# A change to a kernel

A Trainium2 kernel in Tile. Each change is traced through the code before it is run; then its result is given, and at the end why.

## The inputs

From the reference program:

~~~python
D_MODEL = 1024
BATCH = 1
SEQ = 512
DEPTH = 1
CONV_WIDTH = 512
CONV_KERNEL = 31
N_HEADS = 8
QK_NOPE_DIM = 64
QK_ROPE_DIM = 32
V_HEAD_DIM = 64
Q_LORA_RANK = 384
KV_LORA_RANK = 256
ROPE_THETA = 10000.0
Q_BLOCK = 128
QK_HEAD_DIM = QK_NOPE_DIM + QK_ROPE_DIM
MLA_WIDTH = N_HEADS * V_HEAD_DIM
D_FF = 2816
FFN_KERNEL = 3
N_BRANCHES = 2
NORM_EPS = 1e-6
IN_SPLITS = (2 * CONV_WIDTH, Q_LORA_RANK, KV_LORA_RANK, QK_ROPE_DIM, N_BRANCHES * D_MODEL)
D_IN = 2 * CONV_WIDTH + Q_LORA_RANK + KV_LORA_RANK + QK_ROPE_DIM + N_BRANCHES * D_MODEL
ATT_HEADS = 8
ATT_HEAD_DIM = 128
KV_LATENT = 256
IDX_HEADS = 8
IDX_DIM = 64
TOPK_MAX = 256
ATT_SCALE = ATT_HEAD_DIM ** -0.5
INDEX_SCALE = (IDX_HEADS ** -0.5) * (IDX_DIM ** -0.5)
DN_HEADS = 8
DN_DK = 128
DN_DV = 128
CONV_WIDTH_2 = 4
CHUNK = 64
N_GROUPS = 4
EXPERTS_PER_GROUP = 8
N_EXPERTS = N_GROUPS * EXPERTS_PER_GROUP
EXPERT_TOPK = 2
EXPERT_FF = 512
MOE_BLOCK = 128
LN_EPS = 1e-5
RMS_EPS = 1e-6
N_IN = sum(COL_SIZES)
def setup_inputs(seed=0):
    out = dict(first_inputs(seed))
    for name, value in second_inputs(seed + 1).items():
        if name != "x":
            out[name + "_2"] = value
    return out
def setup_inputs(seed=0):
    import zlib
    import numpy as np
    out = dict(_drawn_inputs(seed))
    spreads = {}
    factors = {'norm1_g': 4.662,
     'conv_dw_b': 3.056,
     'conv_ln_g': 4.217,
     'conv_ln_b': 4.872,
     'b_conv_out': 3.364,
     'q_norm_g': 8.0,
     'kv_norm_g': 8.0,
     'norm2_g': 3.224,
     'ffn_dw_b': 3.06,
     'b_ada_2': 3.941,
     'kv_norm_g_2': 8.0,
     'dn_norm_g_2': 26.552}
    for name, (base, spread) in spreads.items():
        noise = np.random.default_rng([zlib.crc32(name.encode()), seed]).standard_normal(out[name].shape)
        drawn = base * np.exp(spread * noise) if base else spread * noise
        out[name] = jnp.asarray(drawn.astype(out[name].dtype))
    for name, factor in factors.items():
        out[name] = (out[name] * factor).astype(out[name].dtype)
    return out
~~~

## The kernel

This version passes the check below. Parts that the changes do not touch are left out, as marked.

~~~python
import math
from contextlib import ExitStack
import numpy as np
import concourse.bacc as bacc
import concourse.bass as bass
import concourse.tile as tile
from concourse import mybir
from concourse.bass_utils import run_bass_kernel_spmd
from concourse.masks import make_identity
from concourse._compat import with_exitstack
F32 = mybir.dt.float32
F32R = mybir.dt.float32r
# ... lines 13 to 16 left out
S = 512
D = 1024
P = 128
NT = S // P
ND = D // P
# ... lines 22 to 38 left out
def tile_model(ctx: ExitStack, tc: tile.TileContext, A: dict, out: bass.AP):
    nc = tc.nc
    V, SC, PE, GP, SY = nc.vector, nc.scalar, nc.tensor, nc.gpsimd, nc.sync
# ... lines 42 to 50 left out
    def nm(s):
        cnt[0] += 1
        return f"{s}_{cnt[0]}"
# ... lines 54 to 62 left out
    def mm(s="mm"):
        return psum.tile([P, S], F32, tag="mm", name=nm(s), bufs=4)
    def acc(s="acc"):
        return psum.tile([P, S], F32, tag="acc", name=nm(s), bufs=4)
    def r(ap):
        return ap.bitcast(F32R)
    def split(src, scale=None, tag=None):
# ... lines 70 to 72 left out
    def split_to(hi, lo, src, scale=None, eng=None):
        if scale is None:
            c = SC.copy(r(hi), src)
            (eng or V).tensor_tensor(r(lo), src, hi, ALU.subtract)
            return c
        else:
            SC.activation(r(hi), src, AF.Copy, scale=scale)
            V.scalar_tensor_tensor(r(lo), src, scale, hi, ALU.mult, ALU.subtract)
# ... lines 81 to 84 left out
    def wload(src, kc, n, pin=False):
# ... lines 86 to 88 left out
    def wsplit(v, kc, n, pin=False):
        wh = wtile("wh", 4)[:, : kc * n]
        wl = wtile("wl", 4)[:, : kc * n]
# ... lines 92 to 99 left out
        PE.matmul(ps, lhsT=wh, rhs=xh, start=start, stop=False)
        PE.matmul(ps, lhsT=wh, rhs=xl, start=False, stop=False)
        PE.matmul(ps, lhsT=wl, rhs=xh, start=False, stop=stop)
    def proj_T(ps, w, c0, xs, cols=P):
        wh, wl = w
# ... lines 105 to 107 left out
    def col_T(wv, c0, xs, s="pc"):
        ps = mm(s)
        proj_T(ps, wload(wv[:, :, c0 : c0 + P], len(xs), P), 0, xs)
        return ps
    def col_T2(wvs, xs, mid, w0=None):
# ... lines 113 to 132 left out
    GP.iota(iota_i, pattern=[[1, 256]], base=0, channel_multiplier=0)
# ... lines 134 to 140 left out
    def cols_group(items, name, eng=SY):
# ... lines 142 to 149 left out
        ps = mm("cols")
# ... lines 151 to 186 left out
        for j, xt in enumerate(xts):
# ... lines 188 to 191 left out
    def rms_rows(xts, ss=None):
# ... lines 193 to 197 left out
        res = []
        for j, xt in enumerate(xts):
# ... lines 200 to 206 left out
    def rms_cols(t, fs, dst, g, b=None):
# ... lines 208 to 210 left out
        for q in range(ND // m):
# ... lines 212 to 218 left out
            for j in range(m):
                c = q * m + j
                hi, lo = dst[c][0][:, tok], dst[c][1][:, tok]
                src = ps[:, j * w : (j + 1) * w]
# ... lines 223 to 243 left out
        tiles = []
# ... lines 245 to 257 left out
        ps = acc("sums")
# ... lines 259 to 262 left out
        ps = mm("row")
# ... lines 264 to 297 left out
    for c in range(4):
# ... lines 299 to 301 left out
        pv = col_T(wk, c * P, h1, "val")
# ... lines 303 to 351 left out
        ps = col_T(wk, 1696 + i * P, h1, "gates")
# ... lines 353 to 358 left out
    def conv_chunk(c):
        u = us[c]
        a = uu[c][1]
        SC.activation(a, u, AF.Identity, scale=dww[:, 15 * 4 + c : 15 * 4 + c + 1], bias=col["conv_dw_b"][:, c : c + 1])
        uc.append(a)
        for j in range(CONV_K):
# ... lines 365 to 368 left out
            yield lambda j=j, lo=lo, hi=hi, s=s: V.scalar_tensor_tensor(
# ... lines 370 to 381 left out
    def kv_weights(two):
        raw = wraw()
# ... lines 384 to 400 left out
        ps = mm("v")
# ... lines 402 to 411 left out
    def m_k(pair):
# ... lines 413 to 423 left out
        for k in range(2):
            lh = wkk[0][:, k, pair * P : (pair + 1) * P]
# ... lines 426 to 433 left out
    def m_q(h):
# ... lines 435 to 438 left out
        SC.copy(qT[nope(e), :], pq[nope(e), :])
        V.tensor_tensor(qT[rope(e), :], pq[rope(e), :], cs_q[rope(e), :], ALU.mult)
        d["p"], d["T"] = [], []
    def m_s(h, qt):
        d = mh[h]
        ps = mm("sc")
        PE.matmul(ps, lhsT=d["q"][:, qt * P : (qt + 1) * P], rhs=d["k"], start=True, stop=True)
        nmx = small(1, "nmx")
        V.reduce_max(nmx, ps, axis=AX.X, negate=True)
# ... lines 448 to 450 left out
        SC.activation(p, ps, AF.Exp, scale=ATT, bias=nmx, accum_out=rs)
        V.reciprocal(rs, rs)
        SC.activation(p, p, AF.Copy, scale=rs)
        d["p"].append(p)
    def m_t(h, kt):
        ps = acc("pT")
# ... lines 457 to 459 left out
    def m_o(h, kt):
# ... lines 461 to 465 left out
        if kt == NT - 1:
            if e == 0:
                oT.append((r(ch("oh")), r(ch("ol"))))
            er = slice(e * 64, e * 64 + 64)
            oh, ol = (o_.bitcast(F32) for o_ in oT[pair])
            split_to(oh[er, :], ol[er, :], d["o"][er, :])
            mh[h] = {}
    def conv_rest():
        for f in cg:
            f()
            yield
# ... lines 477 to 479 left out
        for _ in range(4):
            yield
        row = tok_row(mean)
        sq = []
        for c in range(4):
            V.tensor_tensor(uc[c], uc[c], row, ALU.subtract)
            sq.append(ch("sq"))
            SC.activation(sq[c], uc[c], AF.Square)
            yield
        rstd = norm_cols(sq, CONV_W)
        for _ in range(4):
            yield
        row = tok_row(rstd)
        for c in range(4):
            V.tensor_tensor(uc[c], uc[c], row, ALU.mult)
            yield
        while not last[0]:
            yield
        for c in range(4):
            tc.keep_in_program_order(
                SC.activation(uc[c], uc[c], AF.Silu, scale=col["conv_ln_g"][:, c : c + 1], bias=col["conv_ln_b"][:, c : c + 1]))
        for c in range(4):
            cv.append(split(uc[c]))
            yield
# ... lines 504 to 513 left out
    for h in range(MLA_H):
        last[0] = h >= 7
        for x in ORD:
# ... lines 517 to 521 left out
            elif x[0] == "S":
# ... lines 523 to 532 left out
    for quad in range(4):
        wc_ = wload(wco[:, :, quad * 256 : (quad + 1) * 256], 4, 256)
        wm_ = wload(wmo[:, :, quad * 256 : (quad + 1) * 256], 4, 256)
        for j in range(2):
            c = quad * 2 + j
            pc, pm = mm("yc"), mm("ym")
            proj_T(pc, wc_, j * P, cv)
            proj_T(pm, wm_, j * P, oT)
            g1, g2 = sgates[c], sgates[8 + c]
            V.scalar_tensor_tensor(g1, pc, col["b_conv_out"][:, c : c + 1], g1, ALU.add, ALU.mult)
            V.tensor_tensor(g2, pm, g2, ALU.mult)
            V.tensor_tensor(g1, g1, g2, ALU.add)
            merged.append(split(g1))
    for t in range(NT):
        x_sb[t] = pp("xres", "x")
        GP.dma_start(x_sb[t], A["x"][0, t * P : (t + 1) * P, :])
    def out_N(w, acts, K, evac, kbase=0):
        wv = kview(w)
        for half in range(2):
            accs = [acc("on") for _ in range(NT)]
            for k0 in range(0, K, 2):
                n = min(2, K - k0)
                wh, wl = wload(wv[:, kbase + k0 : kbase + k0 + n, half * 512 : (half + 1) * 512], n, 512)
                for k in range(n):
                    for t in range(NT):
                        ah, al = (a[:, t * P : (t + 1) * P] for a in acts[k0 + k])
                        first, last = k0 + k == 0, k0 + k == K - 1
                        PE.matmul(accs[t], lhsT=ah, rhs=wh[:, k, :], start=first, stop=False)
                        PE.matmul(accs[t], lhsT=ah, rhs=wl[:, k, :], start=False, stop=False)
                        PE.matmul(accs[t], lhsT=al, rhs=wh[:, k, :], start=False, stop=last)
            for t in range(NT):
                evac(t, half, accs[t])
    def out_T(w, acts, K, evac, store, then, kbase=0):
        wv = kview(w)
        accs = [acc("on") for _ in range(NT)]
        for k0 in range(0, K, 2):
            n = min(2, K - k0)
            wh, wl = wload(wv[:, kbase + k0 : kbase + k0 + n, 0:S], n, S)
            for k in range(n):
                for t in range(NT):
                    a, b = (x[:, t * P : (t + 1) * P] for x in acts[k0 + k])
                    mm3(accs[t], a, b, wh[:, k, :], wl[:, k, :], k0 + k == 0, k0 + k == K - 1)
# ... lines 575 to 577 left out
        for k0 in range(0, K, 2):
            n = min(2, K - k0)
            v = wraw()[:, : n * S]
            SY.dma_start(v.rearrange("p (k n) -> p k n", k=n), wv[:, kbase + k0 : kbase + k0 + n, S:])
            wh, wl = (x[:, : n * S] for x in store(k0 // 2))
            split_to(wh, wl, v)
            ws.append([r(x).rearrange("p (k n) -> p k n", k=n) for x in (wh, wl)])
        for t in range(NT):
            ps = acc("on")
            for k in range(K):
                a, b = (x[:, t * P : (t + 1) * P] for x in acts[k])
                wh, wl = ws[k // 2]
                mm3(ps, a, b, wh[:, k % 2, :], wl[:, k % 2, :], k == 0, k == K - 1)
            evac(t, 1, ps)
            then(t)
    def add_res(t, half, ps):
        xs = x_sb[t][:, half * 512 : (half + 1) * 512]
        V.tensor_tensor(xs, xs, ps, ALU.add)
    h2d = chunks_T()
    h2, f2 = rr(h2d), []
    def then2(t):
        f2.extend(rms_rows(x_sb[t : t + 1]))
        if t > 0:
            rms_cols(t - 1, f2[t - 1 : t], h2d, col["norm2_g"])
    out_T(A["w_out"][0], merged, ND, add_res, lambda i: (pp("pa", "woh"), pp("pb", "wol")), then2)
    dram = ctx.enter_context(tc.tile_pool(name="dram", bufs=1, space=bass.MemoryType.DRAM))
    mod_d = dram.tile([48, P], F32, name="mod_d")
    mod_row = mod_d.rearrange("(o c) p -> o (c p)", o=1)
    def mod_gen():
        cond = cpool.tile([P, ND], F32, name="cond")
        tc.keep_in_program_order(SC.activation(cond, col["c_2"], AF.Silu))
        wada = A["w_ada_2"][0].rearrange("(k p) n -> p k n", p=P)
        pend = []
        def finish():
            n, a = pend.pop(0)
            sl = slice(n * S, (n + 1) * S)
# ... lines 614 to 616 left out
            SY.dma_start(row[0:1, :], A["b_ada_2"][0:1, sl])
            V.tensor_tensor(row[0:1, :], ps[0:1, :], row[0:1, :], ALU.add)
            SY.dma_start(mod_row[:, sl], row[0:1, :])
        for n in range(12):
            sl = slice(n * S, (n + 1) * S)
            a = ch("moda")
            for half in range(4):
                rv = pp("pa", "wada").rearrange("p (k n) -> p k n", k=2)
                SY.dma_start(rv, wada[:, half * 2 : half * 2 + 2, sl])
# ... lines 626 to 633 left out
                if half % 2:
                    yield
# ... lines 636 to 645 left out
    for c in range(NFF):
# ... lines 647 to 660 left out
        SC.activation(ys[0], ys[0], AF.Silu)
        V.tensor_tensor(ys[0], ys[0], ys[1], ALU.mult)
        act.append(split(ys[0], tag="pb" if c % (NFF // 2) < 4 else None))
# ... lines 664 to 674 left out
    def brow(ap, s="brow"):
        ts = [ch(s), ch(s)]
        for i in range(2):
            SY.dma_start(ts[i], ap[:, i * S : (i + 1) * S].partition_broadcast(P))
        return ts
    gf = brow(A["norm_f_g"].rearrange("(o d) -> o d", o=1))
    x_d = dram.tile([S, D], F32, name="x_d")
    hd = chunks_T()
    h, f3 = rr(hd), []
    def cols3(t):
        rms_cols(t, f3[t : t + 1], hd, sc1, sh1)
        for i in range(2):
            GP.tensor_tensor(x_sb[t][:, i * S : (i + 1) * S], f3[t][i], gf[i], ALU.mult)
        GP.dma_start(x_d[t * P : (t + 1) * P, :], x_sb[t])
    def then3(t):
        f3.extend(rms_rows(x_sb[t : t + 1]))
        if t > 0:
            cols3(t - 1)
    def store3(i):
        if i < 3:
            return wtile("wh", 4), wtile("wl", 4)
# ... lines 696 to 701 left out
    rawx = wraw()[:, : ND * 88]
    rx = rawx.rearrange("p (k n) -> p k n", k=ND)
    SY.dma_start(rx[:, :, 0:72], w2[:, :, 1792:1864])
    SY.dma_start(rx[:, :, 72:88], w2[:, :, 4936:4952])
    wx = wsplit(rawx, ND, 88)
    psx, *pss = col_T2([(w2, 1280 + i * P) for i in range(3)], h, lambda: cols3(3), wx)
    kidx, wab = ch("kidx"), ch("wab")
    SC.copy(kidx[0:64, :], psx[0:64, :])
    SC.copy(kidx[64:128, :], psx[0:64, :])
    SC.copy(wab[0:24, :], psx[64:88, :])
    ps = mm("wab")
# ... lines 713 to 719 left out
    for i in range(4):
        ps = pss[i] if i < 3 else col_T(w2, 1280 + i * P, h, "qidx")
        t_ = ch("qidx")
        SC.copy(t_, ps)
        qidx.append(t_)
    big = cpool.tile([P, S], F32, name="big")
    GP.memset(big, 0.0)
    GP.affine_select(big, big, pattern=[[-1, S]], compare_op=ALU.is_ge, fill=-1e30, base=384, channel_multiplier=1)
    smask = [big[:, 384:512]]
    iscs = []
    for t in range(1, NT):
# ... lines 731 to 733 left out
        for hh in range(8):
            rows_ = slice((hh % 2) * 64, (hh % 2) * 64 + 64)
            ps = mm("isc")
# ... lines 737 to 741 left out
    def topk_gen():
        for t in range(1, NT):
# ... lines 744 to 746 left out
            for i in range(16):
                m8 = small(8, "m8")
                src = isc if i == 0 else work
                V.max(m8, src)
                V.match_replace(work, m8, src, -3e38)
                yield
# ... lines 753 to 760 left out
    def gates2(c0):
        res = []
        for i in range(8):
# ... lines 764 to 766 left out
            res.append(g)
        return res
    def branch(wname, acts, gat, add=None):
        wv = kview(A[wname][0])
        for c in range(8):
            ps = col_T(wv, c * P, acts, "br")
# ... lines 773 to 775 left out
            yield c
    y_d = dram.tile([(32 + 15) * 64, D], F32, name="y_d")
    zt = ch("zt")
    GP.memset(zt, 0.0)
    for hf in range(2):
        SY.dma_start(y_d[15 * P :, hf * S : (hf + 1) * S].rearrange("(a p) n -> p a n", p=64),
# ... lines 782 to 785 left out
    SY.dma_start(dtb, A["dt_bias_2"].partition_broadcast(P))
    nea = cst(8, "nea")
    SY.dma_start(nea, A["a_log_2"].partition_broadcast(P))
# ... lines 789 to 812 left out
    GP.memset(upper, 1.0)
    GP.affine_select(upper, upper, pattern=[[1, P]], compare_op=ALU.is_ge, fill=0.0, base=0, channel_multiplier=-1)
    ub = cpool.tile([P, P], mybir.dt.bfloat16, name="ub")
    ob = cpool.tile([P, P], mybir.dt.bfloat16, name="ob")
    V.tensor_tensor(ub, upper, ident, ALU.subtract)
    V.tensor_copy(ob, ones)
    ps = mm("G")
# ... lines 820 to 823 left out
    V.tensor_tensor(ktail, ps[:, 32:64], G, ALU.subtract)
# ... lines 825 to 831 left out
    GP.memset(capT, 0.0)
    GP.affine_select(capT, capT, pattern=[[1, P]], compare_op=ALU.is_ge, fill=-1e30, base=0, channel_multiplier=-1)
    lmask = []
    for m in (16, 32, 64):
        mk = cst(P, f"lm{m}")
        GP.memset(mk, 1.0)
        v3 = mk.rearrange("p (b e j) -> p b e j", e=2, j=m)
        if m < 64:
            GP.affine_select(v3, v3, pattern=[[-2 * m, P // (2 * m)], [0, 2], [0, m]], compare_op=ALU.is_ge, fill=0.0, base=0, channel_multiplier=1)
            GP.affine_select(v3, v3, pattern=[[2 * m, P // (2 * m)], [0, 2], [0, m]], compare_op=ALU.is_ge, fill=0.0, base=m - 1, channel_multiplier=-1)
        else:
            GP.affine_select(mk, mk, pattern=[[0, P]], compare_op=ALU.is_ge, fill=0.0, base=m - 1, channel_multiplier=-1)
        GP.memset(v3[:, :, 0, :], 0.0)
# ... lines 845 to 857 left out
    for im in simg + stimg:
        for e in range(2):
            SY.dma_start(img_rows(im, e), zt.rearrange("p (t c) -> p t c", t=NT))
    b4 = lambda x: x.rearrange("p (t c) -> p t c", t=NT)
    mb = lambda mk: mk.rearrange("p (o c) -> p o c", o=1).to_broadcast([P, NT, P])
    cs = [slice(t * P, (t + 1) * P) for t in range(NT)]
    st = [{} for _ in range(8)]
    def panel(w, fin):
        wh, wl = w
        ps = mm("pc")
        for k in range(ND):
            mm3(ps, wh[:, k, :], wl[:, k, :], h[k][0], h[k][1], k == 0, k == ND - 1)
            if k == ND - 1:
                fin(ps)
            yield
    def f_panel(hh, i):
        return (1864, 2888, 3912)[i] + hh * P, lambda ps: f_conv(hh, i, ps)
    def f_conv(hh, i, ps):
# ... lines 876 to 880 left out
        raw = ch("dnraw")
        SC.copy(raw, ps)
        SC.activation(y, raw, AF.Copy, scale=wc(3))
        for j in range(3):
            s_ = 3 - j
            V.scalar_tensor_tensor(y[:, s_:], raw[:, : S - s_], wc(j), y[:, s_:], ALU.mult, ALU.add)
        SC.activation(y, y, AF.Silu)
    c4 = lambda x: x.rearrange("p (t o) -> p t o", o=1).to_broadcast([P, NT, P])
    hcols = lambda x, hh: x.rearrange("p (t h) -> p t h", t=NT)[:, :, hh : hh + 1].to_broadcast([P, NT, P])
    def f_rows(hh, i):
        d = st[hh]
        y = d["qkv"[i]]
        ps = mm("rows")
# ... lines 894 to 896 left out
        SC.copy(n, ps)
# ... lines 898 to 907 left out
    def f_cols(hh, i):
        d = st[hh]
        n = d["n" + "qk"[i]]
        ps = mm("cols")
        for t in range(NT):
            PE.transpose(ps[:, cs[t]], n[:, cs[t]], ident)
        SC.copy(d["qkv"[i]], ps)
    def f_grow(hh):
        d = st[hh]
        ps = mm("Grow")
# ... lines 918 to 921 left out
        for t in range(NT):
            cidx = t * 8 + hh
            V.scalar_tensor_tensor(dT[:, cs[t]], ps[:, cs[t]], G[:, cidx : cidx + 1], capT, ALU.subtract, ALU.min)
        SC.activation(dT, dT, AF.Exp)
    def f_kk(hh):
# ... lines 927 to 929 left out
        ps = mm("kk")
# ... lines 931 to 935 left out
        SY.dma_start(img_rows(bimg[hh // 2 % 2], hh % 2), b4(B))
    def f_qk(hh):
# ... lines 938 to 940 left out
        ps = mm("qk")
# ... lines 942 to 944 left out
        ps = mm("vT")
        for t in range(NT):
            PE.transpose(ps[:, cs[t]], d["v"][:, cs[t]], ident)
        SC.copy(d["vr"], ps)
    def dn_diag(g):
# ... lines 950 to 953 left out
        SY.dma_start(b16(Dg), img_diag(bimg[i2]))
        GP.memset(X, 0.0)
        GP.memset(X[:, 0:256:17], 1.0)
        for i in range(1, 16):
            L = b16(Dg)[:, 0:i, i]
            Xv = X.rearrange("p (r c) -> p c r", r=16)[:, 0:i, 0:i]
            pv = pr[:, : i * i].rearrange("p (c j) -> p c j", c=i)
            V.tensor_tensor(pv, Xv, L.rearrange("p (o j) -> p o j", o=1).to_broadcast([64, i, i]), ALU.mult)
            V.tensor_reduce(X[:, i * 16 : i * 16 + i], pv, axis=AX.X, op=ALU.add, negate=True)
        V.tensor_copy(b16(XT), X.rearrange("p (a b) -> p b a", a=16))
        SY.dma_start(img_diag(simg[i2]), b16(X))
        SY.dma_start(img_diag(stimg[i2]), b16(XT))
        res = []
        for e in range(2):
            St, ST = ch("S"), ch("ST")
            SY.dma_start(b4(St), img_rows(simg[i2], e))
            SY.dma_start(b4(ST), img_rows(stimg[i2], e))
            res.append((St, ST))
        return res
    def dn_levels(B, St, ST):
        for lv in range(3):
# ... lines 975 to 979 left out
            SC.copy(Pm, ps)
            yield
# ... lines 982 to 984 left out
            if lv < 2:
# ... lines 986 to 988 left out
                V.tensor_tensor(St, St, ps1, ALU.subtract)
            V.tensor_tensor(ST, ST, ps2, ALU.subtract)
            yield
    def dn_steps(hh, o, ss, q, k, vr, kr, qk, B, ST):
        state = None
        for t in range(NT):
            cidx = t * 8 + hh
            cc = slice(cidx, cidx + 1)
# ... lines 997 to 999 left out
            if t > 0:
                PE.matmul(ps[:, cs[0]], lhsT=k[:, cs[t]], rhs=state, start=True, stop=True)
                V.scalar_tensor_tensor(rr, ps[:, cs[0]], neG[:, cc], vr[:, cs[t]], ALU.mult, ALU.add)
                yield
# ... lines 1004 to 1007 left out
            yield
# ... lines 1009 to 1027 left out
            yield
    def c_z(hh):
        def fin(ps):
            z = st[hh]["z"] = ch("z")
            SC.activation(z, ps, AF.Silu)
# ... lines 1033 to 1038 left out
    def c_outT(hh):
        o = oD[hh]
        ps = mm("oT")
# ... lines 1042 to 1074 left out
    slots = [[None, []] for _ in range(8 * 4 + 10)]
    fops = {"R": f_rows, "G": f_grow, "C": f_cols, "K": f_kk, "Q": f_qk, "O": c_out, "T": c_outT}
    for g in range(4):
# ... lines 1078 to 1082 left out
        for i, f, *x in (OPS3 if g == 3 and OPS3 else OPS):
            if f == "D":
                op = c_diag, (g,)
            elif f in "LS":
# ... lines 1087 to 1095 left out
    def prep(i):
        if i < len(slots) and slots[i][0]:
            c0 = slots[i][0][0]
            ws[i] = wload(w2[:, :, c0 : c0 + P], ND, P, pin=i in PINS)
    prep(0)
    prep(1)
    for i, (pn, ops) in enumerate(slots):
        gen = panel(ws[i], pn[1]) if pn else iter(())
        done = 0
        for k in range(ND):
# ... lines 1106 to 1108 left out
            while done < len(ops) and (done + OFF) * ND <= (k + 1) * len(ops):
# ... lines 1110 to 1116 left out
    for j in range(2):
        ps = col_T(w2, 1024 + j * P, h, "ckv")
        t_ = ch("ckv")
        SC.copy(t_, ps)
# ... lines 1121 to 1132 left out
    for half in range(2):
        raw = wraw()
        wuvv = A["w_uv_2"][0][half * 4 : half * 4 + 4].rearrange("h (k p) d -> p k h d", p=P)
        for k in range(2):
            SY.dma_start(raw[:, k * S : (k + 1) * S].rearrange("p (h d) -> p h d", h=4), wuvv[:, k])
        wh, wl = wsplit(raw, 2, S)
        for t in range(NT):
            ps = mm("v2")
            for k in range(2):
                mm3(ps, ckvs[k][0][:, cs[t]], ckvs[k][1][:, cs[t]], wh[:, k, :], wl[:, k, :], k == 0, k == 1)
            v_ = ch("v2")
            SC.copy(v_, ps)
# ... lines 1145 to 1149 left out
    def a_q(hh):
# ... lines 1151 to 1153 left out
        wh, wl = wuk[-1]
        ps = col_T(w2, hh * P, h, "q2")
        q = d["q"] = ch("q2")
        SC.copy(q, ps)
        ps = mm("k2")
        for k in range(2):
            j = 2 * (hh % 4) + k
            mm3(ps, wh[:, j, :], wl[:, j, :], ckvs[k][0], ckvs[k][1], k == 0, k == 1)
# ... lines 1162 to 1164 left out
    def a_s(hh, t):
        d = ah[hh]
        nk = (t + 1) * P
        ps = mm("s2")
        PE.matmul(ps[:, :nk], lhsT=d["q"][:, cs[t]], rhs=d["k"][:, :nk], start=True, stop=True)
        if t % 2 == 0:
            d["p"].extend(halves(pp("xres", "p2")))
# ... lines 1172 to 1176 left out
        SC.activation(p, p, AF.Exp, scale=ATT2, bias=mx, accum_out=rs)
        V.reciprocal(rs, rs)
        SC.activation(p, p, AF.Copy, scale=rs)
    def a_t(hh, kt):
        ps = acc("pT2")
# ... lines 1182 to 1184 left out
        if kt % 2 == 0:
            SC.copy(pT[:, kt * P :], ps[:, kt * P :])
# ... lines 1187 to 1203 left out
    for hh in range(8):
        for x in ORD2:
# ... lines 1206 to 1208 left out
            elif x[0] == "S":
# ... lines 1210 to 1218 left out
    NE, CAP = 32, 64
    NOV = 15
    gt1 = brow(mod_row[:, 2 * D : 3 * D], "gt1")
    lg, lb = brow(A["ln_g_2"][0, 0:1, :], "lg"), brow(A["ln_b_2"][0, 0:1, :], "lb")
    hg, hb = brow(mod_row[:, 4 * D : 5 * D], "sc2"), brow(mod_row[:, 3 * D : 4 * D], "sh2")
    for i in range(2):
        GP.tensor_scalar(gt1[i], gt1[i], 1.0, None, ALU.add)
        SC.activation(hg[i], hg[i], AF.Copy, scale=1.0 / ALPHA, bias=1.0 / ALPHA)
        SC.activation(lg[i], lg[i], AF.Copy, scale=ALPHA)
        SC.activation(lb[i], lb[i], AF.Copy, scale=ALPHA)
# ... lines 1229 to 1233 left out
    wr = ch("wr")[:, : ND * 36].rearrange("p (k n) -> p k n", k=ND)
    SY.dma_start(wr[:, :, 0:4], kview(A["w_route_grp_2"][0]))
    SY.dma_start(wr[:, :, 4:36], kview(A["w_route_exp_2"][0]))
    for t in range(NT):
        x_sb[t] = pp("xres", "x")
        SY.dma_start(x_sb[t], x_d[t * P : (t + 1) * P, :])
        GP.tensor_scalar(x_sb[t][:, :S], x_sb[t][:, :S], ALPHA, None, ALU.mult)
    bns = [small(12, "bn", dt=F32) for _ in range(NT)]
    def add_res2(t, half, ps):
        xs = x_sb[t][:, half * S : (half + 1) * S]
        y = ch("y")
        V.tensor_tensor(y, ps, gt1[half], ALU.mult)
        if half == 0:
            GP.tensor_tensor(xs, xs, y, ALU.add)
        else:
            V.scalar_tensor_tensor(xs, xs, ALPHA, y, ALU.mult, ALU.add)
        V.bn_stats(bns[t][:, half * 6 : half * 6 + 6], xs)
# ... lines 1251 to 1256 left out
    for k0 in range(0, ND, 2):
        wh, wl = wload(wo2[:, k0 : k0 + 2, 0:S], 2, S)
        for k in range(2):
            for t in range(NT):
                ah, al = (a[:, cs[t]] for a in ms[k0 + k])
                mm3(accs[t], ah, al, wh[:, k, :], wl[:, k, :], k0 + k == 0, k0 + k == ND - 1)
# ... lines 1263 to 1265 left out
    for k0 in range(0, ND, 2):
        v = wraw()
        SY.dma_start(v.rearrange("p (k n) -> p k n", k=2), wo2[:, k0 : k0 + 2, S:])
        wh, wl = (wtile("wh", 4), wtile("wl", 4)) if k0 < 6 else (wraw(), wraw())
        split_to(wh, wl, v)
        wo_hl.append([r(x).rearrange("p (k n) -> p k n", k=2) for x in (wh, wl)])
    pl = acc("rl")
    plv = pl[:, : NT * 36].rearrange("p (t n) -> p t n", t=NT)
    hN = []
# ... lines 1275 to 1283 left out
    def logits(t):
        hT = []
        for q in range(2):
            ps = mm("hT")
# ... lines 1288 to 1292 left out
                if q == 0 and t == NT - 1:
                    V.tensor_scalar(f[:, cs[j]], ps[:, cs[j]], hgc[:, c : c + 1], hbc[:, c : c + 1], ALU.mult, ALU.add)
                else:
                    SC.activation(f[:, cs[j]], ps[:, cs[j]], AF.Identity, scale=hgc[:, c : c + 1], bias=hbc[:, c : c + 1])
            hT.append(f)
        for c in range(ND):
            PE.matmul(plv[:, t, :], lhsT=hT[c // 4][:, cs[c % 4]], rhs=wr[:, c, :], start=c == 0, stop=c == ND - 1)
    def norm_h(t):
        fs = []
        for i in range(2):
            hs = slice(i * S, (i + 1) * S)
            f, xs = ch("hrow"), x_sb[t][:, hs]
            V.tensor_tensor(xs, xs, lg[i], ALU.mult)
            GP.tensor_tensor(xs, xs, lb[i], ALU.add)
            GP.tensor_tensor(f, xs, hg[i], ALU.mult)
            GP.tensor_tensor(f, f, hb[i], ALU.add)
            fs.append(f)
        return fs
# ... lines 1311 to 1319 stand in the diff
        ps = acc("on")
        for k in range(ND):
            ah, al = (a[:, cs[t]] for a in ms[k])
            wh, wl = wo_hl[k // 2]
            mm3(ps, ah, al, wh[:, k % 2, :], wl[:, k % 2, :], k == 0, k == ND - 1)
        add_res2(t, 1, ps)
        norm_z(t)
        if t > 0:
            logits(t - 1)
            hr.append(norm_h(t - 1))
        if t > 1:
            halve_h(t - 2, hr[t - 2])
    logits(NT - 1)
    hr.append(norm_h(NT - 1))
    for t in (NT - 2, NT - 1):
        halve_h(t, hr[t])
    panels.close()
    ep1 = ctx.enter_context(tc.tile_pool(name="ep1", bufs=1, side="right", reuse_waits="tile"))
# ... lines 1338 to 1344 stand in the diff
        if not loop and ex:
            if nraw[0] >= N1 + N2:
                return ex.pop(0)
        if loop:
            i = N1
        else:
            nraw[0] += 1
        if i < N1:
            return ep1.tile([P, D], F32, tag="eraw", name=nm("eraw"), bufs=N1)
# ... lines 1354 to 1371 stand in the diff
    def rs_(n):
        if scr[1] + n > 512:
            scr[:] = [etile("scr"), 0]
        scr[1] += n
        return scr[0][:, scr[1] - n : scr[1]]
    def rt(n, name, dt=F32, keep=False):
        if keep:
            return cpool.tile([P, NT, n], dt, name="r_" + name)
        return rs_(NT * n).bitcast(dt).rearrange("p (t n) -> p t n", t=NT)
    def bc(ap, n):
        return ap.to_broadcast([P, NT, n])
    lg_ = rt(36, "lgt")
    V.tensor_copy(lg_, plv)
    def argmax(src, n, oh, name):
        mx, ix = rt(1, name + "m"), rt(1, name + "i")
        io = iota.rearrange("p (o n) -> p o n", o=1)[:, :, :n].to_broadcast([P, NT, n])
        V.tensor_reduce(mx, src, axis=AX.X, op=ALU.max)
        V.tensor_tensor(oh, src, bc(mx, n), ALU.is_lt)
        V.scalar_tensor_tensor(oh, oh, 64.0, io, ALU.mult, ALU.add)
        V.tensor_reduce(ix, oh, axis=AX.X, op=ALU.min)
# ... lines 1392 to 1398 left out
    m32 = rt(NE, "m32")
    V.tensor_tensor(m32.rearrange("p t (g e) -> p t g e", g=4), lg_[:, :, 4:36].rearrange("p t (g e) -> p t g e", g=4),
                    pen.rearrange("p t (g o) -> p t g o", o=1).to_broadcast([P, NT, 4, 8]), ALU.add)
    E = [rt(NE, "E0"), rt(NE, "E1")]
    m1 = argmax(m32, NE, E[0], "a")
    V.scalar_tensor_tensor(m32, E[0], -3.4e38, m32, ALU.mult, ALU.add)
    m2 = argmax(m32, NE, E[1], "b")
    Mb = cpool.tile([P, NT, NE], mybir.dt.bfloat16, name="Mb")
    V.tensor_tensor(Mb, E[0], E[1], ALU.add)
    ps = mm("rank")
    rk = ps[:, : NT * NE].rearrange("p (t n) -> p t n", t=NT)
    pc = ps[:, NT * NE : (NT + 1) * NE]
# ... lines 1411 to 1414 left out
        PE.matmul(pc, lhsT=ob, rhs=Mb[:, t, :], start=t == 0, stop=t == NT - 1)
    b3 = lambda x: x.rearrange("p (o n) -> p o n", o=1).to_broadcast([P, NT, NE])
    rankf, rowt, rj = rt(NE, "rankf"), rt(NE, "rowt"), [rt(NE, "rj0"), rt(NE, "rj1")]
    rowm = cpool.tile([P, 2, NT], F32, name="rowm")
    V.tensor_tensor(rankf, rk, b3(sbase), ALU.add)
    V.tensor_scalar(rowt, rk, float(CAP), float(NE * CAP), ALU.is_ge, ALU.mult)
# ... lines 1421 to 1424 left out
    def ohtile():
        return ep2.tile([P, NT * 256], F32, tag="oh", name=nm("oh"), bufs=1)
    def onehot(rel, n, weights=None, bufs=None, oh=None):
        if oh is None:
            oh = bufs[0] if bufs else ohtile()
        ov = oh[:, : NT * n].rearrange("p (t n) -> p t n", t=NT)
        for t in range(NT):
            o1 = (bufs[1][:, t * 256 : t * 256 + n] if bufs else ep2.tile([P, 256], F32, tag="oh1", name=nm("oh1"), bufs=2)[:, :n])
            if weights is None:
                V.tensor_scalar(o1, iota[:, :n], rel[:, t : t + 1], None, ALU.is_equal)
                V.scalar_tensor_tensor(r(ov[:, t, :]), iota[:, :n], rel[:, NT + t : NT + t + 1], o1, ALU.is_equal, ALU.add)
            else:
                V.tensor_scalar(o1, iota[:, :n], rel[:, t : t + 1], weights[0][:, t, :], ALU.is_equal, ALU.mult)
                V.tensor_scalar(ov[:, t, :], iota[:, :n], rel[:, NT + t : NT + t + 1], weights[1][:, t, :], ALU.is_equal, ALU.mult)
                V.tensor_tensor(ov[:, t, :], ov[:, t, :], o1, ALU.add)
        return ov
# ... lines 1441 to 1445 left out
    ov0 = onehot(mflat, 256, bufs=oh0)
    def routing():
        ge, gs, e2 = rt(4, "ge"), rt(1, "gs"), rt(1, "e2")
        tc.keep_in_program_order(V.tensor_tensor(ge, gl, bc(gm, 4), ALU.subtract))
        SC.activation(ge, ge, AF.Exp)
        tc.keep_in_program_order(V.tensor_tensor(e2, m2, m1, ALU.subtract))
        SC.activation(e2, e2, AF.Exp)
        tc.keep_in_program_order(V.tensor_reduce(gs, ge, axis=AX.X, op=ALU.add))
        V.reciprocal(gs, gs)
        tc.keep_in_program_order(V.tensor_scalar(gate1, e2, 1.0, None, ALU.add))
# ... lines 1456 to 1458 left out
        nbi = rs_(NE).bitcast(I32)
        nb = rs_(NE)
# ... lines 1461 to 1464 left out
        oend = [nb, rs_(NE), rs_(NE)]
        cur = 0
        for i, sft in enumerate((1, 2, 4, 8, 16)):
            nxt = 1 + i % 2
            V.tensor_copy(oend[nxt][:, :sft], oend[cur][:, :sft])
            V.tensor_tensor(oend[nxt][:, sft:], oend[cur][:, sft:], oend[cur][:, : NE - sft], ALU.add)
            cur = nxt
        oe = oend[cur]
        obase = rs_(NE)
        V.tensor_tensor(obase, oe, nb, ALU.subtract)
        V.tensor_scalar(obase, obase, float(CAP), float(NE * CAP - CAP), ALU.mult, ALU.add)
        V.tensor_tensor(obase, obase, sbase, ALU.subtract)
        V.tensor_scalar(rowt, rk, float(CAP), None, ALU.is_ge)
# ... lines 1478 to 1484 left out
        ovc = rs_(NOV * NE)[0:1].rearrange("p (b e) -> p b e", b=NOV)
        V.tensor_tensor(ovc, oe[0:1, :].rearrange("p (o e) -> p o e", o=1).to_broadcast([1, NOV, NE]),
                        iota[0:1, :NOV].rearrange("p (b o) -> p b o", o=1).to_broadcast([1, NOV, NE]), ALU.is_le)
        V.tensor_reduce(ovf[:, 0:NOV], ovc, axis=AX.X, op=ALU.add)
        V.tensor_scalar(ovf[:, 0:NOV], ovf[:, 0:NOV], float(NE - 1), None, ALU.min)
        V.tensor_copy(ovf[:, 15:16], oe[0:1, NE - 1 : NE])
        V.tensor_copy(ovi, ovf)
        V.tensor_scalar(relv, rflat, -float(NE * CAP), None, ALU.add)
    gate1, gate2 = rt(1, "gate1", keep=True), rt(1, "gate2", keep=True)
    rowf = cpool.tile([P, 2, NT], F32, name="rowf")
    rflat = rowf.rearrange("p j t -> p (j t)")
    rows_i = cpool.tile([P, 2, NT], I32, name="rows_i")
    ovi = cpool.tile([1, 16], I32, name="ovi")
    relv = cpool.tile([P, 8], F32, name="relv")
    gt2 = ep2.tile([P, S], F32, name="gt2")
    for half in range(2):
        SY.dma_start(gt2[half * CAP : (half + 1) * CAP, :], mod_row[:, 5 * D + half * S : 5 * D + (half + 1) * S].partition_broadcast(CAP))
    GP.tensor_scalar(gt2, gt2, 1.0, None, ALU.add)
    def gather(rel, ne, res, ov=None):
        n = ne * CAP
# ... lines 1505 to 1551 stand in the diff
        ps = mm("hT")
        for c in range(4):
            PE.transpose(ps[:, c * CAP : (c + 1) * CAP], g[:CAP, c * P : (c + 1) * P], ident[:CAP, :CAP])
        hT = ep2.tile([P, 4 * CAP], F32, tag="ehT", name=nm("ehT"), bufs=2)
        V.tensor_copy(hT, ps[:, : 4 * CAP])
        yield
        py = acc("py")
        for c in range(4):
            raw = raws[c] if raws else ew(wd, 1, c, loop)
            for half in range(2):
                PE.matmul(py[half * CAP : (half + 1) * CAP, :], lhsT=hT[:, c * CAP : (c + 1) * CAP], rhs=raw[:, half * S : (half + 1) * S],
                          start=c == 0, stop=c == 3)
            if c == 3:
                for half in range(2):
                    q, hs = slice(half * CAP, (half + 1) * CAP), slice(half * S, (half + 1) * S)
                    if rg is None:
                        V.tensor_tensor(y[:, hs], py[q, :], gt2[q, :], ALU.mult)
                    else:
                        V.scalar_tensor_tensor(y[:, hs], py[q, :], rg[q, :], gt2[q, :], ALU.mult, ALU.mult)
            yield
# ... lines 1572 to 1574 left out
    def overflow():
        n_ov = nc.values_load(ovi[0:1, 15:16], min_val=0, max_val=NOV)
        with tc.For_i(0, n_ov, 1) as ib:
            ei = nc.values_load(ovi[0:1, bass.ds(ib, 1)], engines=(mybir.EngineType.SP,), min_val=0, max_val=NE - 1)
            dyn = lambda w: w[bass.ds(ei, 1)].rearrange("o k n -> (o k) n")
            xo, go = [], []
            run(gather(relv, 1, xo))
            run(gate_up(dyn(wg), dyn(wu), (xo[0], 0), go, loop=True))
            yo = ytile()
            run(down(dyn(wd), go[0], yo[:CAP, :], loop=True))
            SY.dma_start(y_d[bass.ds(ib * CAP + NE * CAP, CAP), :], yo[:CAP, :])
            V.tensor_scalar(relv, relv, -float(CAP), None, ALU.add)
    E_OV = 8
    xg, gx = [], []
    gx.append(gather(None, 4, xg, ov0))
    downs, done = [], []
    for e in range(NE):
        if e % 2 == 0:
            y = ytile()
        if e % 4 == 0 and e < NE - 4 and e != E_OV:
# ... lines 1595 to 1601 stand in the diff
            ov = onehot(rel_cols(NE * CAP - P), P, (gate1, gate2), oh=ohw)
            ps = mm("ohT")
            for t in range(NT):
                PE.transpose(ps[:, cs[t]], ov[:, t, :], ident)
                V.tensor_scalar(dg[:, cs[t]], ident, gate2[:, t, :], None, ALU.mult)
            V.tensor_scalar(r(ohT), ps, 0.0, None, ALU.not_equal)
            ps = mm("rg")
            for i in range(2):
                for t in range(NT):
                    for half in range(2):
                        PE.matmul(ps[half * CAP : (half + 1) * CAP, i : i + 1], lhsT=ov[:, t, i * CAP : (i + 1) * CAP], rhs=ones[:, 0:1],
                                  start=t == 0, stop=t == NT - 1)
            rgs = small(2, "rg")
            V.tensor_copy(rgs, ps[:, 0:2])
        g = []
        rawg, rawd = (), ()
        if e == 0:
            rawg = raws0
            routing()
            next(gx[0])
            next(gx[0])
# ... lines 1623 to 1632 stand in the diff
                downs.append(down(wd[e - 1], gp, yp, rawd, rg=rgs[:, 0:1] if e == NE - 1 else None))
            downs = [d for d in downs if next(d, 1) is None]
            if i == 2 and e > 2 and e % 2:
                GP.dma_start(y_d[(e - 3) * CAP : (e - 1) * CAP, :], yd)
            n = e % 4 * 8 + i
            if e == 0:
                if i < 3:
                    next(gx[0])
                    next(gx[0])
            elif e < NE - 4 and (n >= 16 and n % 2 == 0 if e < 4 else n % 3 == 0):
                next(gx[-1], None)
        gp, yp = g[0], y[e % 2 * CAP : (e % 2 + 1) * CAP, :]
        if e % 2:
            yd = y
    for d in downs:
        run(d)
    rawsd = [ew(wd[NE - 1], 1, c) for c in range(4)]
    yas = []
    for t in range(NT):
        for j in range(2):
            ya = eraw()
# ... lines 1654 to 1661 stand in the diff
            split_to(yh[q, hs], yl[q, hs], y[q, hs])
    pf = {}
    for t in range(NT):
        for half in range(2):
            ps = mm("fin") if t < 2 else acc("fin")
            for i, yy in enumerate((yh, yl)):
                PE.matmul(ps, lhsT=r(ohT)[:, cs[t]], rhs=r(yy)[:, half * S : (half + 1) * S], start=i == 0, stop=False)
            pf[t, half] = ps
    stats = {}
    YA = 'VVVA'
    YB = 'VPPA'
    FIN = ('GG', 'VG', 'VV', 'VV')
    TAIL = ((0, 0), (0, 1), (1, 0), (0, 2), (1, 1), (2, 0, 1), (0, 3), (3, 1), (3, 0), (1, 2), (1, 3), (2, 2, 3), (3, 2), (3, 3))
    eng = {"V": V, "G": GP}
    def add(how, dst, rows, gate, other):
        if how == "V":
            tc.keep_in_program_order(V.scalar_tensor_tensor(dst, rows, gate, other, ALU.mult, ALU.add))
        else:
            SC.activation(rows, rows, AF.Copy, scale=gate)
            GP.tensor_tensor(dst, rows, other, ALU.add)
    def sums(t):
# ... lines 1683 to 1686 left out
        for half in range(2):
            hs = slice(half * S, (half + 1) * S)
            if YB[t] == "P":
                PE.matmul(pf[t, half], lhsT=dg[:, cs[t]], rhs=yb[:, hs], start=False, stop=False)
            PE.matmul(pf[t, half], lhsT=ident, rhs=(ya if YB[t] == "P" else x_sb[t])[:, hs], start=False, stop=True)
# ... lines 1692 to 1708 left out
    def finish(t):
        rstd, nmr = norms[t]
        for half in range(2):
            hs = slice(half * S, (half + 1) * S)
            f = x_sb[t][:, hs]
            SC.activation(f, pf[t, half], AF.Identity, scale=rstd, bias=nmr)
            eng[FIN[t][0]].tensor_tensor(f, f, lg2[:, hs], ALU.mult)
            eng[FIN[t][1]].tensor_tensor(f, f, lb2[:, hs], ALU.add)
            SY.dma_start(out[0, t * P : (t + 1) * P, hs], f)
# ... lines 1718 to 1722 left out
def kernel(**inputs):
# ... lines 1724 to 1729 left out
    out = nc.dram_tensor("out_0_dram", (1, S, D), F32, kind="ExternalOutput").ap()
# ... lines 1731 to 1734 left out
~~~

## The check

Each version is built for the chip and then run in the instruction-level simulator with its race detector on. The run must end, and the outputs must be finite and agree with the reference within bounds. A version can fail by a data race, a semaphore race, a deadlock, NaN or inf, wrong values, a read of memory that it has not written, or a refusal by the build. The simulator fills memory that was never written with NaN and refuses most reads of bytes that still belong to an earlier tile. Tile gives a tile its slot at its first write; tiles of one tag take their slots in the order in which the code first writes them, while other ready work may be reordered; a deadlock over slots is found when the kernel is built.

## Change 1, to the kernel above

~~~diff
--- before.py
+++ after.py
@@ -1311,9 +1311,10 @@
     def halve_h(t, fs):
         hh_, hl_ = pp("pa", "hNh"), pp("pb", "hNl")
         for i in range(2):
-            hs = slice(i * S, (i + 1) * S)
-            tc.keep_in_program_order(SC.copy(r(hh_[:, hs]), fs[i]))
-            tc.keep_in_program_order((GP if t == NT - 1 else V).tensor_tensor(r(hl_[:, hs]), fs[i], hh_[:, hs], ALU.subtract))
+            pm = lambda x: x.rearrange("p (c j) -> p j c", c=ND)[:, i * 64 : (i + 1) * 64, :]
+            f = fs[i].rearrange("p (j c) -> p j c", c=ND)
+            tc.keep_in_program_order(SC.copy(pm(r(hh_)), f))
+            tc.keep_in_program_order((GP if t == NT - 1 else V).tensor_tensor(pm(r(hl_)), f, pm(hh_), ALU.subtract))
         hN.append((r(hh_), r(hl_)))
     hr = []
     for t in range(NT):
@@ -1338,7 +1339,7 @@
     dense.close()
     ep2 = ctx.enter_context(tc.tile_pool(name="ep2", bufs=1, side="left", reuse_waits="tile"))
     N1 = NRAW + 8
-    N2 = 14 - N1
+    N2 = 10
     nraw, ex = [0], []
     def eraw(loop=False):
         i = nraw[0] % (N1 + N2)
@@ -1354,18 +1355,21 @@
         return ep2.tile([P, D], F32, tag="eraw2", name=nm("eraw"), bufs=N2)
     def ew(src, n, q, loop=False):
         raw = eraw(loop)
-        SY.dma_start(raw.rearrange("p (k n) -> p k n", k=n), src.rearrange("(k p) n -> p k n", p=P)[:, q * n : (q + 1) * n, :])
+        if n == 2:
+            SY.dma_start(raw, src.rearrange("(p k) n -> p (k n)", k=ND)[:, q * D : (q + 1) * D])
+        else:
+            SY.dma_start(raw, src[q * P : (q + 1) * P, :])
         return raw
     wg, wu, wd = A["w_gate_2"][0], A["w_up_2"][0], A["w_down_2"][0]
-    raws0 = [ew(w, 2, q) for w in (wg[0], wu[0]) for q in range(4)]
+    raws0 = [ew(w, 2, q) for q in range(4) for w in (wg[0], wu[0])]
     def ytile():
         return ep2.tile([P, D], F32, tag="ey", name=nm("ey"), bufs=2)
     def etile(s):
         return ep2.tile([P, 512], F32, tag="eh", name=nm(s), bufs=6)
     def xtile():
-        return ep2.tile([P, ND * 512], F32, tag="xs", name=nm("xs"), bufs=2)
+        return ep2.tile([P, ND * 256], F32, tag="xs", name=nm("xs"), bufs=2)
     first = xtile()
-    ex.extend(first[:, i * D : (i + 1) * D] for i in range(4))
+    ex.extend(first[:, i * D : (i + 1) * D] for i in range(2))
     xs0 = xtile()
     scr = [etile("scr"), 0]
     oh0 = [ytile(), ytile()]
@@ -1505,47 +1509,33 @@
         ov_ = ov is None
         if ov_:
             ov = onehot(rel, n)
-        xs = xtile() if ov_ else xs0
-        xv = xs[:, : ND * 2 * n].rearrange("p (c e s j) -> p c e s j", c=ND, e=ne, s=2)
-        res.append(r(xs[:, : ND * 2 * n]).rearrange("p (c e n) -> p c e n", c=ND, e=ne))
+        xs = (xtile() if ov_ else xs0)[:, : ND * n].rearrange("p (c e j) -> p c e j", c=ND, e=ne)
+        res.append(xs)
         for c in range(ND):
             ps = mm("xg")
-            for s_ in range(2):
-                for t in range(NT):
-                    PE.matmul(ps[:, s_ * n : (s_ + 1) * n], lhsT=hN[t][s_][:, c * P : (c + 1) * P], rhs=r(ov[:, t, :]),
-                              start=t == 0, stop=t == NT - 1)
-            pv = ps[:, : 2 * n].rearrange("p (s e j) -> p e s j", s=2, e=ne)
+            for t in range(NT):
+                for s_ in range(2):
+                    PE.matmul(ps[:, :n], lhsT=hN[t][s_][:, c * P : (c + 1) * P], rhs=r(ov[:, t, :]),
+                              start=t == 0 and s_ == 0, stop=t == NT - 1 and s_ == 1)
+            pv = ps[:, :n].rearrange("p (e j) -> p e j", e=ne)
             if c % 2 == 0:
-                SC.copy(r(xv[:, c]), pv)
+                SC.copy(xs[:, c], pv)
             else:
-                V.tensor_copy(r(xv[:, c]), pv)
+                V.tensor_copy(xs[:, c], pv)
             yield
-    def gate_up(wg, wu, xs, res, raws=(), loop=False, first=False):
-        acts = []
-        for m, w in ((0, wg), (1, wu)):
-            ps = mm("gu")
-            for q in range(4):
-                raw = raws[4 * m + q] if raws else ew(w, 2, q, loop)
-                wh = ep2.tile([P, D], F32, tag="ewh", name=nm("ewh"), bufs=3)
-                wl = ep2.tile([P, D], F32, tag="ewl", name=nm("ewl"), bufs=3)
-                split_to(wh, wl, raw, eng=GP if first and 4 * m + q < 4 else V)
-                for k in range(2):
-                    lh = xs[0][:, 2 * q + k, xs[1], :]
-                    PE.matmul(ps, lhsT=lh, rhs=r(wh)[:, k * 512 : (k + 1) * 512], start=q == 0 and k == 0, stop=False)
-                    PE.matmul(ps, lhsT=lh, rhs=r(wl)[:, k * 512 : (k + 1) * 512], start=False, stop=q == 3 and k == 1)
-                if q < 3:
+    def gate_up(wg, wu, xs, res, raws=(), loop=False):
+        ps = mm("gu")
+        for q in range(4):
+            rw = raws[2 * q : 2 * q + 2] if raws else [ew(w, 2, q, loop) for w in (wg, wu)]
+            for k in range(2):
+                for m in range(2):
+                    PE.matmul(ps[m * CAP : (m + 1) * CAP, :], lhsT=xs[0][:, 2 * q + k, xs[1], :], rhs=rw[m][:, k * S : (k + 1) * S],
+                              start=q == 0 and k == 0, stop=q == 3 and k == 1)
+                if q < 3 or k == 0:
                     yield
-            tmp = etile("et")
-            g = etile("eg")
-            SC.copy(tmp[:CAP, :], ps[CAP:, :])
-            V.tensor_tensor(g[:CAP, :], ps[:CAP, :], tmp[:CAP, :], ALU.add)
-            if m == 0:
-                SC.activation(g[:CAP, :], g[:CAP, :], AF.Silu)
-            acts.append(g)
-            if m == 0:
-                yield
-        g, u = acts
-        V.tensor_tensor(g[:CAP, :], g[:CAP, :], u[:CAP, :], ALU.mult)
+        g = etile("eg")
+        SC.activation(g[CAP:, :], ps[:CAP, :], AF.Silu)
+        V.tensor_tensor(g[:CAP, :], ps[CAP:, :], g[CAP:, :], ALU.mult)
         res.append(g)
         yield
     def down(wd, g, y, raws=(), loop=False, rg=None):
@@ -1595,7 +1585,7 @@
             gx.append(gather(rel_cols((e // 4 + 1) * 4 * CAP), 4, xg))
         if e == NE - 4:
             xt = xtile()
-            lg2, lb2, ohw, dg = xt[:, :D], xt[:, D : 2 * D], xt[:, 2 * D : 3 * D], xt[:, 3 * D : 3 * D + S]
+            lg2, lb2, ohw, dg = xt[:, :D], xt[:, D : 2 * D], etile("ohw"), etile("dg")
             ohT = ohtile()[:, :S]
             SY.dma_start(lg2, A["ln_g_2"][0, 1:2, :].partition_broadcast(P))
             SY.dma_start(lb2, A["ln_b_2"][0, 1:2, :].partition_broadcast(P))
@@ -1623,10 +1613,10 @@
         if e == E_OV:
             nraw[0] = 0
             rawd = [ew(wd[e - 1], 1, c) for c in range(4)]
-            rawg = [ew(w, 2, q) for w in (wg[e], wu[e]) for q in range(4)]
+            rawg = [ew(w, 2, q) for q in range(4) for w in (wg[e], wu[e])]
             overflow()
             gx.append(gather(rel_cols((e // 4 + 1) * 4 * CAP), 4, xg))
-        gu = gate_up(wg[e], wu[e], (xg[e // 4], e % 4), g, rawg, first=e == 0)
+        gu = gate_up(wg[e], wu[e], (xg[e // 4], e % 4), g, rawg)
         for i in range(8):
             next(gu)
             if i == 2 and e:
@@ -1654,8 +1644,8 @@
             GP.indirect_dma_start(out=ya, out_offset=None, in_=y_d, in_offset=bass.IndirectOffsetOnAxis(ap=rows_i[:, j, t : t + 1], axis=0))
             yas.append(ya)
     run(down(wd[NE - 1], gp, yp, rawsd, rg=rgs[:, 1:2]))
-    yh = ep2.tile([P, D], F32, tag="ewh", name=nm("yh"), bufs=3)
-    yl = ep2.tile([P, D], F32, tag="ewl", name=nm("yl"), bufs=3)
+    yh = ep2.tile([P, D], F32, name="yh")
+    yl = ep2.tile([P, D], F32, name="yl")
     for p0 in (0, CAP):
         for half in range(2):
             q, hs = slice(p0, p0 + CAP), slice(half * S, (half + 1) * S)
~~~

### Trace

1. The diff, hunk by hunk.
- `halve_h`: writes `hh_`/`hl_` (tags pa, pb) through a permuted view `pm`, still via `r()`.
- `N2 = 10`: tag eraw2 gets 10 slots of [P, D]; the ring modulus `N1 + N2` changes.
- `ew`: new DRAM patterns; `raws0` interleaves gate and up.
- `xtile` halves to [P, 2048]; `ex` gets 2 slices instead of 4.
- `gather`: hi and lo accumulate in one PSUM group `ps[:, :n]`; `xs` is plain fp32.
- `gate_up`: no split, ewh/ewl gone; gate and up share one "mm" bank on partitions 0:64 and 64:128; one "eh" tile per expert.
- At `e == NE - 4`: `ohw`, `dg` become "eh" tiles (bufs=6).
- `rawg` interleaved; `first` dropped.
- `yh`, `yl` get their own names.

2. Does the feature permutation agree on both matmul operands? In `halve_h`, `f[p, j, c]` is feature `i*512 + 8j + c`. It lands at column `c*128 + i*64 + j`. With J = i*64 + j the feature is 8J + c, so `hN[..][:, c*P:(c+1)*P]` column J holds feature 8J + c. For i=1, j=63, c=7: feature 1023, column 1023. In `ew`, `"(p k) n -> p (k n)", k=ND` gives partition p the rows 8p..8p+7, 4096 elements; slice q holds rows 8p+2q and 8p+2q+1. `rw[m][:, k*S:(k+1)*S]` is row 8p + 2q + k, matching `xs[0][:, 2*q+k, ...]`. The contraction pairs equal features. For `n == 1`, `src[q*P:(q+1)*P, :]` is the old `(k p)` slice with k = q. Both halves together cover all 1024 columns before `gather` reads.

3. `gather`. With n = 256, `ND * n` = 2048 fills the new `xtile`; in overflow n = 64 uses 512. Eight matmuls per c, `start` only at t=0, s_=0, `stop` at t=3, s_=1: one group summing hi and lo, which rebuilds the token row. Matmul inputs remain float32r, written through `r()`. `xs` is written and read as fp32, against fp32 `rw`.

4. `gate_up` PSUM. m=0 writes partitions 0:64, m=1 writes 64:128, each with `start` at q=0, k=0. The Trainium skill, "PSUM — Partial Sum Buffer", states that a start clears bits only in the quadrants written and that groups in different quadrants of one bank are independent; these are column tiles, not row tiles. The second start leaves the gate sum alone. Yields: 2+2+2+1+1 = 8, matching `range(8)`. `raws[2*q:2*q+2]` matches the interleaved lists. The Silu writes `g[CAP:]`; the multiply has one PSUM input and one SBUF input, both starting at partition 64, and writes `g[:CAP]`, which `down` reads. Tile orders the ScalarE and VectorE reads of the same bank.

5. Are `ohw` and `dg` large enough? `onehot(..., P, ..., oh=ohw)` uses `NT * n` = 512 columns; `dg[:, cs[t]]` reaches 512. Both fit [P, 512].

6. Can six "eh" slots hold the live tiles at the end? `dg` is written at e=28 and read in `sums` at the tail; `ohw` is freed after the transposes and the `rg` matmuls of e=28. The `scr` tiles: `rs_` demands printed are 144, 8+16 or more for the group argmax, 128, 128, 128, 8, 8, then 4×128, then routing's small tiles and `NOV * NE` = 480; about four tiles. `rowt`, `obase` and `ovc` are last used in `routing()` at e=0. `g(e)` is written at i=7 of e, read by the transposes at i=2 of e+1, before `g(e+1)` is written. At e=28 the live set is `ohw`, `dg`, `g(27)` plus any `scr` tile still pending. If slots come from a free pool, `g(28..31)` use the others. If reuse follows strict rotation, after `dg` come only four allocations, `g(28)` to `g(31)`, and `dg`'s slot comes round again only at the sixth. Whether `rel_cols` or the tail lines allocate "eh" is left out. On the printed lines, no allocation waits on `dg`. At e=0 the old code took et, eg, et, eg; the new takes one.

7. "xs" slots (bufs=2). `first` stays live until `ex` is emptied and those readers finish. `ex.pop(0)` fires once `nraw[0] >= N1 + N2`, and a pop does not advance `nraw`. The old threshold was 14, the new is NRAW + 18; NRAW is left out. Draws: e=0 takes 8 (`raws0`), e=1 takes 8+4, e=2 takes 12, total 32; e=3 total 44. Gather 1 (third xs tile) is created at e=0 (`e % 4 == 0 and e < NE - 4`), but the generator advances only for e in 1..3 with `n >= 16` and even: first at e=2, i=0, n=16. It needs a slot while `xs0` is live to e=3, so it needs `first` released. By then 20 draws are done, and the pops come at draws NRAW+19 and NRAW+20.

8. Resolving NRAW. The old `N2 = 14 - N1` is a `bufs` count and must be at least 1 if eraw2 was reached, so NRAW ≤ 5. If NRAW ≤ 0 the pops fall within e=1. Otherwise they fall in e=2, after the code point of the first write to the new xs tile. With NRAW = 4 the pops are draws 23 and 24. Draws 21, 22 are at e=2, i=0 (q=0); `next(gx[-1])` at i=0 then issues the onehot, the c=0 matmuls and `SC.copy(xs[:, 0], pv)`, which waits for a slot. At i=2, q=1 draws 23, 24 into `first`; DMAs on SP and PE matmuls at i=2, 3 read them with `xs0` as lhsT into the "gu" bank. None depends on the blocked copy, and other ready work may be reordered, so they can run and release `first`.

9. Do PSUM slots close a cycle in that window? The "mm" order at e=2: gu(2) written at i=0, xg c=0 at i=0, then at i=2 `down`'s hT and xg c=1. The matmuls that release `first` write gu(2), which already holds its slot, first in order. They finish by i=3 without any further "mm" slot, and "eh" is not needed until i=7. The blocked copies then proceed. A larger NRAW, 5, puts draws 24, 25 in `first`; draw 25 is the first `wd` tile of `down`, after hT, which needs the third mm slot of four; available. No cycle forms.

10. Ring and space. At `E_OV`, `nraw[0] = 0` and 12 draws precede `overflow()`; they need N1 ≥ 12 to stay out of eraw2, where loop draws (`i = N1`) go; N1 is unchanged, and the loop now has 10 slots for pairs. Space in ep2 per partition: xs −16 KiB, ewh/ewl −24 KiB, yh/yl +8 KiB, eraw2 +32 KiB for NRAW=4: net zero. That balance supports NRAW=4; NRAW=5 would give +36 KiB, net +4. `yh`, `yl` are covered by the four `split_to` calls before the `fin` matmuls.

11. Weighing. Layout, PSUM groups, yield counts and sizes close. The riskiest new access is the first write of the third "xs" tile at e=2, ahead of the last use of `first`; it is closed because the reads of `first` go to `ps = mm("gu")`, which is allocated earlier and depends on no blocked copy. Residual risks are a slot deadlock from left-out lines, a space refusal, and a builder refusal of the strided float32r write. The forecast is a pass.

Verdict before the run: it passes the check (chance of passing: 66 in 100).

### Result

The version deadlocked.

~~~text
DeadlockException: Deadlock detected!
Tile oh_2619_13722 (needed by I-13725, InstTensorScalarPtr from kernel.py::1439) is waiting for a slot of tag 'oh' of pool 'ep2' (bufs=1); all of that tag's slots are held by oh_2571_13502.
Tile oh1_2622_13729 (needed by I-13730, InstTensorScalarPtr from kernel.py::1438) is waiting for a slot of tag 'oh1' of pool 'ep2' (bufs=2); all of that tag's slots are held by oh1_2620_13723, oh1_2621_13726.
Tile xs_2529_13217 (needed by I-13528, InstDMACopy from kernel.py::1359) is waiting for a slot of tag 'xs' of pool 'ep2' (bufs=2); all of that tag's slots are held by xs_2530_13218, xs_2576_13515.
Tile eraw_2638_13796 (needed by I-13797, InstDMACopy from kernel.py::1359) is waiting for a slot of tag 'eraw' of pool 'ep1' (bufs=12); all of that tag's slots are held by eraw_2583_13556, eraw_2584_13558, eraw_2588_13582, eraw_2589_13584, eraw_2626_13748, eraw_2627_13750, eraw_2631_13764, eraw_2633_13778, eraw_2634_13780, eraw_2635_13784, eraw_2636_13790, eraw_2637_13794.
Tile eraw_2653_13863 (needed by I-13864, InstDMACopy from kernel.py::1359) is waiting for a slot of tag 'eraw2' of pool 'ep2' (bufs=10); all of that tag's slots are held by eraw_2603_13655, eraw_2606_13665, eraw_2608_13681, eraw_2611_13691, eraw_2617_13716, eraw_2618_13718, eraw_2646_13840, eraw_2647_13842, eraw_2651_13857, eraw_2652_13861.
If the tiles on a line above must be live at the same time, raise bufs= for their tag or give some of them another tag.
  line 1721, in kernel: with tile.TileContext(nc) as tc:
~~~

## Trying a fix

The third line of the message is the root: xs_2529, which is `first`, waits for a slot while xs_2530 (`xs0`) and xs_2576 (the second gather's tile) hold both. Steps 7 to 9 counted a slot for `first` from its `xtile()` call; a slot comes only at the first write. The 'eraw' line gives N1 = 12, so `N2 = 10` moves the first pop to draw 23. Draws 21 and 22 are at e=2, i=0, where the gather already writes xs_2576; draw 23 is at i=2. `first` then needs `xs0` freed, but expert 2's matmuls read both. The other four lines are likely the pile-up behind it. A repair must write and finish reading `first` before e=2. Lowering the pop threshold alone does so and keeps all ten slots.

~~~diff
--- before.py
+++ after.py
@@ -1345,5 +1345,5 @@
         i = nraw[0] % (N1 + N2)
         if not loop and ex:
-            if nraw[0] >= N1 + N2:
+            if nraw[0] >= N1 + N2 - 4:
                 return ex.pop(0)
         if loop:
~~~

The threshold becomes 18, so draws 19 and 20 take `first`: the last up slice and the last `wd` slice of e=1, both at i=6. Their matmuls are issued by i=7, before the e=2 gather writes its tile, so the order becomes `xs0`, `first`, then the gather's tile. Pops do not advance `nraw`, and slot counts and space stay as they were. What remains is a fault hidden behind the deadlock, in the tail or the "eh" tiles. Chance of passing: 79 in 100.

The patched version passed the check.

The run confirms that the earlier pop removes the deadlock and that no second fault shows; the patched version was not run on a chip. It cures the fault and keeps ten slots, giving up only that `first` is drawn after the last four "eraw2" slots; `N2 = 6` would put the pops at the same draws with four fewer "eraw2" slots, and was not run. "must write and finish reading `first` before e=2" is too strong: its first write need only precede the gather's first write, as long as the reads of `first` do not depend on the gather's tile.

## Why change 1 failed

The deciding rule is Tile's, stated with the check: a tile takes its slot at its first write, not at the `tile()` call, and one tag's first writes follow code order. Before the change, the threshold of 14 put the pops at draws 15 to 18, inside e=1, ahead of the gather's first write at e=2.

On a chip. The build stops while the instructions are being ordered, so no program exists and nothing reaches a chip.

The trace in hindsight. Step 7 assumed "`first` stays live until `ex` is emptied", as if the `xtile()` call gave it a slot. For NRAW = 4, step 8 placed the copy and the pops rightly, but said that the copy "waits for a slot", though xs_2576 holds one in the message, and that the DMAs "can run and release `first`". The reordering allowance does not cover first writes within one tag. Asking which line first writes `first` would have shown the DMA in `ew`, third in the tag's order and behind two tiles that cannot be released. Steps 9 and 11 inherit the error.

Step 7's "By then 20 draws are done" is two short: `next(gu)` at e=2, i=0 takes draws 21 and 22 before the gather step. Step 8's "Otherwise they fall in e=2, after the code point" is false for NRAW 1 to 3, where the first pop is draw 20 to 22, ahead of that step. Step 10's N1 ≥ 12 with NRAW ≤ 5 left only 4 or 5, and with either the first pop comes after it.

To carry over. When a change moves the point at which a tile allocated early is first written (here through a ring threshold), order that tag's tiles by first write rather than by `tile()` call. Then check that each first write beyond `bufs` waits on a holder none of whose accesses depends on the waiting tile, directly or through other work; here expert 2's matmuls, which are not the last readers of `xs0`, do.
